# A change to a kernel

A Trainium2 kernel in raw Bass. Each change is traced through the code before it is run; then its result is given, and at the end why.

## The inputs

From the reference program:

~~~python
D_MODEL = 1024
BATCH = 1
SEQ = 128
DEPTH = 2
DEC_BATCH = 1
DEC_SEQ = 512
PAST_LEN = 128
GRID_W = 64
HEAD_DIM = 64
H_A = 4
H_B = 8
H_C = 8
KV_C = 2
NA_KH = 8
NA_KW = 16
ROPE_THETA = 10000.0
N_EXPERTS = 16
N_GROUPS = 4
EXPERTS_PER_GROUP = N_EXPERTS // N_GROUPS
TOP_K = 2
D_EXPERT = 256
Q_BLOCK = 128
N_BRANCH = 3
BRANCH_W = H_B * HEAD_DIM
LN_EPS = 1e-5
RMS_EPS = 1e-6
IN_SPLITS = (2 * H_A * HEAD_DIM, 2 * H_A * HEAD_DIM, H_A * 2 * HEAD_DIM,
             H_B * HEAD_DIM, H_B * HEAD_DIM, H_B * HEAD_DIM,
             H_C * HEAD_DIM, KV_C * HEAD_DIM, KV_C * HEAD_DIM)
V_PIECES = (2, 5, 8)
kernel_name = 'hybrid_diffusion_parallel_mixer_step'
~~~

The reference program's inputs, by name, type and shape:

~~~text
x_prompt: float32 [1, 128, 1024]
x_sample: float32 [1, 512, 1024]
c: float32 [1, 1024]
cache_a_k: float32 [1, 2, 128, 2, 4, 64]
cache_a_v: float32 [1, 2, 128, 4, 128]
cache_b_k: float32 [1, 2, 128, 8, 64]
cache_b_v: float32 [1, 2, 128, 8, 64]
cache_c_k: float32 [1, 2, 128, 2, 64]
cache_c_v: float32 [1, 2, 128, 2, 64]
c_ctx: float32 [1024]
w_mod: float32 [2, 1024, 6144]
b_mod: float32 [2, 6144]
w_in: float32 [2, 1024, 3840]
w_gate: float32 [2, 1024, 3072]
b_gate: float32 [2, 3072]
lam: float32 [2, 4, 64]
a_subln: float32 [2, 128]
rpb: float32 [2, 8, 15, 31]
c_qnorm: float32 [2, 64]
c_knorm: float32 [2, 64]
w_br: float32 [2, 3, 512, 1024]
w_o: float32 [2, 1024, 1024]
ln_g: float32 [2, 2, 1024]
ln_b: float32 [2, 2, 1024]
w_router: float32 [1024, 16]
router_bias: float32 [16]
moe_w1: float32 [2, 16, 1024, 256]
moe_w3: float32 [2, 16, 1024, 256]
moe_w2: float32 [2, 16, 256, 1024]
~~~

## The kernel

This version passes the check below. Parts that the changes do not touch are left out, as marked.

~~~python
import math
import numpy as np
import concourse.bass as bass
from concourse import mybir
from contextlib import ExitStack
D = 1024
KB = D // 128
DEPTH = 2
LAT = 4
NT = LAT + 1
CTX = LAT
TOK = NT * 128
# ... lines 13 to 130 left out
def build_kernel(nc, A, OUT):
# ... lines 132 to 141 left out
    with ctx:
# ... lines 143 to 204 left out
        lnst = area(26112, 16 * NT).rearrange("p (t a) -> p t a", t=NT)
# ... lines 206 to 209 left out
        h2 = area(13824, 2048).rearrange("p (s n) -> p s n", s=2)
        SH = area(15872, 2048).rearrange("p (v n) -> p v n", v=2)
        SC = area(24064, 2048).rearrange("p (v n) -> p v n", v=2)
# ... lines 213 to 244 left out
        def raw_logits(t):
            return ps[:, 5, 128:128 + NE] if t == CTX else ps[:, 4, NE * t:NE * t + NE]
# ... lines 247 to 289 left out
        h_out = [sem("expert_inputs_stored_0"), sem("expert_inputs_stored_1")]
# ... lines 291 to 297 left out
        v_h2, v_rt, v_hot, v_idx, v_nmr = sem("h2_ready"), sem("chosen_ready"), sem("slot_onehot_ready"), sem("slot_tokens_ready"), sem("mean_ready")
# ... lines 299 to 313 left out
        g_rs, g_mb, g_zero = sem("rstd_ready"), sem("bias_masked"), sem("kT_zeroed")
# ... lines 315 to 320 left out
            def step(self, ins, s, wait=True):
                ins.then_inc(s, 1)
                self.n[s.num] = self.n.get(s.num, 0) + 1
                if wait:
                    self.eng.wait_ge(s, self.n[s.num])
# ... lines 326 to 330 left out
        def kept_bank(layer, i):
            return 5 if layer == 0 and i == CTX else bank_of(i)
# ... lines 333 to 342 left out
        NEW_K = [i for i, (br, c, t) in enumerate(PU) if t == CTX and CHUNK_TYPE[c] in ("k", "kv") and not turned(c)]
# ... lines 344 to 390 left out
        def further_ranks(ch, j):
# ... lines 392 to 397 left out
            ch.step(nc.vector.tensor_scalar(rk, rk, ovf[:, 1, col], None, ALU.subtract), v_chain)
        def half_stats(ch, t, n):
            ch.step(nc.vector.bn_stats(lnst[:, t, 6 * n:6 * n + 6], x[:, t, 512 * n:512 * n + 512]), v_chain)
        def whole_stats(ch, t):
            ch.step(nc.vector.bn_aggr(lnst[:, t, 12:14], lnst[:, t, 0:12]), v_chain)
            ch.step(nc.vector.tensor_scalar(small[:, 32 + t:33 + t], lnst[:, t, 13:14], LN_EPS, None, ALU.add), v_lnv)
        def scale_power(pool, ch, t):
            pool.wait_ge(v_lnv, t + 1)
            ch.step(nc.gpsimd.tensor_tensor(lnst[:, t, 15:16], small[:, 32 + t:33 + t], half[:, 0:1], ALU.pow), g_rs)
# ... lines 407 to 477 left out
        for layer in range(DEPTH):
# ... lines 479 to 481 left out
            with nc.Block(no_gpsimd_drain=True) as block:
# ... lines 483 to 518 left out
                def _(pool):
# ... lines 520 to 543 left out
                    for br in range(3):
                        ns, vw = (4, 512) if br < 2 else (2, 128)
                        if br:
                            pool.wait_ge(pe_pv, ITEMS * br)
                        elif layer:
                            for t in range(NT):
                                pool.wait_ge(a_n, t + 1)
                            pool.dma_start(A["x_state"].rearrange("t p n -> p t n"), x[:]).then_inc(x_out, 16)
                        pool.dma_start(KT[:, 0:ns, 640:768], A["cache_kT"][layer, br][:, 0:ns, :]).then_inc(cache_k_in, 16)
                        pool.dma_start(V[:, 5, 0:vw], A["cache_v"][layer, br][:, 0:vw]).then_inc(cache_v_in, 16)
                        if br == 1:
                            if layer == 0:
                                pool.wait_ge(consts_in, 16 * len(names))
                            load_bias(0)
                            for lo in MB_ZERO:
                                ch.step(nc.gpsimd.memset(MB[:, :, lo:lo + 128], 0.0), g_zero)
                            if layer == 0:
                                zero_row = y_all[ZERO_ROW:ZERO_ROW + 1, :].rearrange("r (p n) -> (r p) n", p=8)
                                pool.dma_start(zero_row, MB[0:8, 0, MB_ZERO[0]:MB_ZERO[0] + 128]).then_inc(zero_out, 16)
                            for g in range(LAT):
                                masked_bias(0, g)
                            load_bias(1)
                        for c in CHUNKS[br]:
                            if c in (6, 7):
                                for t in range(NT):
                                    pool.wait_ge(v_sq, 5 + 5 * (c - 6) + t + 1)
                                    nh = 8 if c == 6 else 2
                                    powers(small[:, 8:8 + nh], small[:, 0:nh])
                            i = PU.index((br, c, CTX))
                            typ = CHUNK_TYPE[c]
                            if typ == "k" and turned(c):
                                pool.wait_ge(a_copy, AU.index(PU.index((br, c, units(c) - 1))) + 1)
                                pool.dma_start(OUT["bk"][layer].rearrange("p (b t) -> p b t", b=4), KT[:, :, LTOK:TOK]).then_inc(new_k_out, 16)
                                pool.wait_ge(new_k_out, 16 * (br + 1))
                            elif typ in ("k", "kv"):
                                q = QU.index(i)
                                if i in DU:
                                    pool.wait_ge(v_unit, DU.index(i) + 1)
                                else:
                                    pool.wait_ge(a_copy, AU.index(i) + 1)
                                if typ == "k":
                                    pool.dma_start(OUT["ak"][layer], tok[:, q % 2, 0:512]).then_inc(new_k_out, 16)
                                else:
                                    pool.dma_start(OUT["ck"][layer].rearrange("t (h d) -> t h d", h=2),
                                                   tok[:, q % 2, 0:256].rearrange("p (h a d) -> p h a d", h=2, a=2)[:, :, 0, :]).then_inc(new_k_out, 16)
                                pool.wait_ge(new_k_out, 16 * (br + 1))
                            if typ in ("v", "kv"):
                                pool.wait_ge(a_copy, AU.index(i) + 1)
                                pool.dma_start(OUT[("av", "bv", "cv")[br]][layer], V[:, CTX, 0:vw]).then_inc(new_v_out, 16)
                                pool.wait_ge(new_v_out, 16 * (br + 1))
                        if br == 0:
                            for u in range(5):
                                pool.wait_ge(v_sq, u + 1)
                                powers(small[:, 8:12], small[:, 0:4])
                        if br == 1:
                            for b in range(1, 4):
                                for g in range(LAT):
                                    masked_bias(b, g)
                                if b < 3:
                                    load_bias(b + 1)
                    pool.wait_ge(pe_pv, 3 * ITEMS)
                    pool.dma_start(rows[:], A["rows"][layer]).then_inc(rows_in, 16)
                    pool.wait_ge(mrow_out, 16 * 2 * STRIPS)
                    def spread(dst, q, s):
                        for v in range(2):
                            pool.dma_start(dst[:, v, :], A["mrows"][v, q].partition_broadcast(128)).then_inc(s, 16)
                    spread(G1, 0, g1_in)
                    if not last_layer:
                        pool.wait_ge(pe_mod, 5)
                    spread(SH, 1, g_in)
                    spread(SC, 2, g_in)
                    if not last_layer:
                        pool.wait_ge(v_z, 3 * KB)
                        pool.dma_start(par[:], A["par"][layer + 1]).then_inc(next_par_in, 16)
# ... lines 618 to 623 stand in the diff
                    pool.wait_ge(h_out[0], 16 * ((NT + 1) // 2))
                    pool.wait_ge(h_out[1], 16 * (NT // 2))
                    def gather_weights(e):
                        if e >= 3:
                            pool.wait_ge(v_y, e - 2)
                        pool.indirect_dma_start(out=slot_w[:, e, :], out_offset=None, in_=A["comb"],
                                                in_offset=bass.IndirectOffsetOnAxis(ap=idx[:, e:e + 1], axis=0)).then_inc(wg_in[e % 3], 16)
                    for e in range(NB):
                        pool.wait_ge(v_idx, e + 1)
                        if e >= 3:
                            pool.wait_ge(pe_xg, e - 2)
                        gather(e, e % 3)
                        if e == 2:
                            pool.wait_ge(v_h2, NT)
                            spread(G2, 3, g2_in)
                            pool.wait_ge(w_out, 16)
                        for n in range(3) if e == 2 else range(e, e + (e > 2)):
                            gather_weights(n)
                    for n in range(3):
                        pool.wait_ge(wg_in[n], 16 * len(range(n, NB, 3)))
                    for s in (cache_k_in, cache_v_in):
                        pool.wait_ge(s, 48)
                    pool.wait_ge(bias_in, 16 * 4)
                    pool.wait_ge(rows_in, 16)
                    if layer == 0:
                        pool.wait_ge(count_in, 16)
                        pool.wait_ge(consts_in, 16 * len(names))
                    pool.wait_ge(g_in, 16 * 4)
                    pool.wait_ge(g1_in, 16 * 2)
                    if layer:
                        pool.wait_ge(x_out, 16)
                    if not last_layer:
                        pool.wait_ge(next_par_in, 16)
                    pool.wait_ge(g2_in, 32)
                    for s in range(3):
                        pool.wait_ge(xg_in[s], 16 * len(range(s, NB, 3)))
                    if layer == 0:
                        pool.wait_ge(zero_out, 16)
                    pool.dma_reset(all_sems)
                    if last_layer:
                        for n in range(2):
                            pool.wait_ge(y_out[n], 16 * stores(layer, NE, n))
                        pool.wait_ge(v_x, NT)
                        pool.wait_ge(v_yrow, 2)
                        for t in range(EARLY):
                            fetch_last(pool, t)
                        pool.wait_ge(v_ov, 1)
                @block.tensor
                def _(pe):
                    piece, owed, waited = [0], [0], set()
                    by_pe = [i for i in range(n_pieces) if not summed_by_dve(layer, i)]
                    def take(kind, j=0):
                        i = by_pe[piece[0] + j]
                        assert pieces[i][1][0] == kind, (pieces[i], kind)
                        if i not in waited and i >= (PRELOADED if layer else 0):
                            waited.add(i)
                            pe.wait_ge(full[slot_of(layer, i)], 16 * loads_by(layer, i))
                        return ring[:, slot_of(layer, i), :]
                    def used(n):
                        owed[0] += n
                        piece[0] += n
                    def mm(out, w, m, start, stop, frees=True, **kw):
                        ins = nc.tensor.matmul(out, w, m, start=start, stop=stop, **kw)
                        if frees and owed[0]:
                            owed[0] -= 1
                            ins.then_inc(freed, 1)
                        return ins
                    n_mod = [0]
                    def mod_piece(n, ahead):
                        if n == 0 and n_mod[0]:
                            pe.wait_ge(a_mod, n_mod[0])
                        w = take("mod", ahead)
                        for j in range(STRIPS):
                            ins = mm if j < STRIPS - 1 else nc.tensor.matmul
                            last = ins(ps[32 * j:32 * j + 32, 6, :], cs[:, 2 * n + j // 2, :], w[:, 512 * j:512 * j + 512],
                                       start=n == 0, stop=n == KB // 2 - 1)
                        if n == KB // 2 - 1:
                            last.then_inc(pe_mod, 1)
                            n_mod[0] += 1
                    def sum_partials(g, acc):
                        pe.wait_ge(v_freed, KB * g)
                        if n_mod[0]:
                            pe.wait_ge(a_mod, n_mod[0])
                        for v in range(2):
                            for j in range(STRIPS):
                                last = nc.tensor.matmul(ps[32 * j:32 * j + 32, 6, :], unit_col[:, v, :], acc[v][:, 512 * j:512 * j + 512],
                                                        start=v == 0, stop=v == 1)
                        last.then_inc(pe_mod, 1)
# ... lines 712 to 727 left out
                    if layer == 0:
# ... lines 729 to 740 left out
                        transpose_x(CTX, 0)
                        pe.wait_ge(a_raw, NT)
                    def transpose_unit(q):
# ... lines 744 to 748 left out
                        if layer == 0 and q == 1:
                            pe.wait_ge(a_copy, AU.index(CTX) + 1)
# ... lines 751 to 756 left out
                    def first_units(h):
                        for t in range(NT):
                            if t == CTX:
# ... lines 760 to 775 left out
                    def project(br):
                        for n, c in enumerate(CHUNKS[br]):
                            if layer == 0 and br == 0 and n == 0:
                                for h in range(2):
                                    first_units(h)
                                continue
                            if layer and br == 0 and n == 0:
                                transpose_x(0, 4)
                            for t in range(units(c)):
# ... lines 785 to 793 left out
                                for k in range(KB):
# ... lines 795 to 804 left out
                                    if turned(c):
# ... lines 806 to 808 left out
                                        continue
# ... lines 810 to 847 left out
                    def scores(br, i):
                        if i == 0:
# ... lines 850 to 852 left out
                            for b in range(4):
                                for a in range(2):
                                    last = score_tile(br, b, a, CTX, ps[:, 2 * a, 128 * b:128 * b + 128], 512, 128)
# ... lines 856 to 901 left out
                    def mix_values(br, i):
# ... lines 903 to 907 left out
                        if i == 0:
                            for b in range(4):
                                if br == 0:
                                    last = nc.tensor.matmul(ps[:, 5, 128 * b:128 * b + 128], PT[:, 0, 128 * b:128 * b + 128],
                                                            V[:, CTX, 128 * b:128 * b + 128], start=True, stop=True)
                                else:
                                    for a in range(2):
                                        vh = 2 * b + a if br == 1 else b // 2
                                        last = nc.tensor.matmul(ps[64 * a:64 * a + 64, 5, 128 * b:128 * b + 128], V[:, CTX, 64 * vh:64 * vh + 64],
# ... lines 917 to 1005 left out
                    def router_strips(t):
                        for r in range(2):
                            pe.wait_ge(a_h2T, t + 1 + (t == CTX and r == 1))
                            if r == 0 and t:
                                pe.wait_ge(a_strip, t)
                            for j in range(STRIPS):
                                k = STRIPS * r + j
                                last = mm(ps[32 * j:32 * j + 32, 5, 0:128], wr_gain[:, int(t == CTX), k, :], hT[:, k, 128 * t:128 * t + 128],
# ... lines 1014 to 1128 left out
                def _(act):
# ... lines 1130 to 1148 left out
                    def modulate(t, first=0):
                        v = int(t == CTX)
# ... lines 1151 to 1158 left out
                    def norm_tile(t):
                        act.wait_ge(v_nmr, t + 1)
                        ch.step(nc.scalar.activation(x[:, t, :], x[:, t, :], ACT.Identity, scale=lnst[:, t, 15:16], bias=lnst[:, t, 14:15]), a_n)
                    if layer == 0:
# ... lines 1163 to 1168 left out
                        for t in range(NT):
                            if t == CTX:
# ... lines 1171 to 1173 left out
                        for h in range(2):
# ... lines 1175 to 1177 left out
                            modulate(CTX, KB // 2 * h)
# ... lines 1179 to 1198 left out
                    def project(br):
                        if br == 2:
                            act.wait_ge(new_k_out, 32)
                        for c in CHUNKS[br]:
                            for t in range(units(c)):
# ... lines 1204 to 1207 left out
                                if i in AU:
# ... lines 1209 to 1225 left out
                                    elif CHUNK_TYPE[c] in ("v", "kv"):
                                        if t == CTX and br:
# ... lines 1228 to 1251 left out
                            filled = upto
                            keep_unit(q)
                    def gates(br, hs):
                        for h in hs:
                            m, part = divmod(h, 2)
                            if br == 0 and h == 0:
                                act.wait_ge(v_lam, 3)
                            if br == 2 and h == 0:
                                act.wait_ge(v_z, 2 * KB)
                            if layer and br == 1 and h == 0:
                                act.wait_ge(x_out, 16)
                            act.wait_ge(pe_gate, 16 * br + h + 1)
                            ch.step(nc.scalar.activation(sg[br][:, m, 320 * part:320 * part + 320], ps[:, 6 + part, 0:320], ACT.Tanh,
                                                         scale=0.5, bias=bgate[:, 8 * br + m:8 * br + m + 1]), a_sg)
                    def exps(br, i):
                        act.wait_ge(v_max, max_done(br, i))
                        if i == 0:
                            ch.step(nc.scalar.activation(P[:, 0, :, 0:512], P[:, 0, :, 0:512], ACT.Exp), a_exp)
                            return
                        if i >= 2:
                            act.wait_ge(pe_pt, probs_ready(br, i - 2, chunks(br, i - 2) - 1))
                        n = 2 * (i % 8)
                        w = width(br, lat(i)[1])
                        for a in range(2):
                            dst = P[:, i % 2, a, 0:w]
                            src = dst if br == 1 else pair_score[:, a, :]
                            ins = nc.scalar.activation(dst, src, ACT.Exp, bias=nmax[:, n + a:n + a + 1], accum_out=rsum[:, n + a:n + a + 1])
                        ch.step(ins, a_exp)
                    def keep_probs(br, i, cs_):
                        for c in cs_:
                            act.wait_ge(pe_pt, probs_ready(br, i, c))
                            if c == 0 and i:
                                act.wait_ge(pe_pv, item(br, i))
                            if i and br == 0:
                                dst, src = PT[:, 0, :], flat(3, 640)
                            else:
                                w = 512 if i == 0 or br == 2 else width(br, lat(i)[1])
                                dst, src = PT[:, c, 0:w], ps[:, 3 + c, 0:w]
                            ch.step(nc.scalar.copy(dst, src), a_pt)
                    def keep_out(u):
                        act.wait_ge(pe_at, u + 1)
                        src = ps[:, 3, :]
                        dst = oT[:, :, 512:640] if u == 0 else oT[:, u - 1, 0:512]
                        ch.step(nc.scalar.copy(dst, src.rearrange("p (b t) -> p b t", b=4) if u == 0 else src), a_oT)
                    def attend(br):
                        for s in range(SLOT_COUNT):
                            if s:
                                gates(br, halves(br, s, 0))
                            if s:
                                keep_probs(br, s - 1, range(min(chunks(br, s - 1), 2)))
                            if s < ITEMS:
                                exps(br, s)
                            gates(br, [h for at in range(3) for h in halves(br, s, at) if s == 0 or at])
                            if br == 0 and s >= 3 and unit_done(s - 3) is not None:
                                keep_out(unit_done(s - 3))
                        if br == 0:
                            keep_out(4)
                    for br in range(3):
                        project(br)
                        if br == 2:
                            act.wait_ge(mrow_out, 16 * 2 * STRIPS)
                            for v in range(2):
                                with nc.allow_non_contiguous_dma(reason="columns of two rows"):
                                    act.dma_start(cols2[:, v], A["mrows"][v, 1:3].rearrange("q (k p) -> p q k", p=128)).then_inc(cols_in, 16)
                        attend(br)
                        if layer == 0 and br == 0:
                            for lo in range(NE + 1, NE + EXTRA, 4):
                                n = min(4, NE + EXTRA - lo)
                                act.dma_start(A["y_rows"][lo:lo + n], A["x"][0:n]).then_inc(y_init, 16)
                    def keep_strips(t):
                        act.wait_ge(pe_strip, t + 1)
                        if t >= 2:
# ... lines 1324 to 1330 stand in the diff
                    act.wait_ge(v_z, 3 * KB)
                    for t in range(NT):
                        act.dma_start(x[:, t, :], (A["x_state"] if layer else A["x"])[t]).then_inc(xt_in[t], 16)
                    for t in range(NT - 1):
                        store_h2(t)
                        act.wait_ge(pe_hT, 2 * t + 2)
                        ch.step(nc.scalar.copy(hT[:, :, 128 * t:128 * t + 128], flat(6, 1024).rearrange("p (k t) -> p k t", k=KB)), a_h2T)
                        if t:
                            keep_strips(t - 1)
                    keep_strips(NT - 2)
                    for n in range(2):
                        act.wait_ge(pe_hT, 2 * NT - 1 + n)
                        ch.step(nc.scalar.copy(hT[:, 4 * n:4 * n + 4, 128 * CTX:128 * CTX + 128], ps[:, 6 + n, :].rearrange("p (k t) -> p k t", k=4)), a_h2T)
                    keep_strips(NT - 1)
                    act.wait_ge(v_logit, 4)
                    ch.step(nc.scalar.activation(route[:, 0], logit, ACT.Tanh, scale=0.5), a_rt)
                    store_h2(NT - 1)
                    def keep_tokens(e):
                        act.wait_ge(pe_xg, e + 1)
                        if e >= 2:
                            act.wait_ge(pe_h, e - 1)
                        ch.step(nc.scalar.copy(xgT[:, e % 2].rearrange("p k t -> p (k t)"), flat(2, 1024)), a_xg)
                    def store_output(e):
                        act.wait_ge(v_y, e + 1)
                        act.dma_start(A["y_rows"][e], ysb[:, e % 2, :]).then_inc(y_out[e % 2], 16)
                    keep_tokens(0)
                    act.wait_ge(v_w, 1)
                    act.dma_start(A["comb"].rearrange("(t p) e -> p t e", p=128), route[:, 7]).then_inc(w_out, 16)
                    gates_ready = 2 + 10 + 2 + (2 if layer else 0)
                    for e in range(NB):
                        if e + 1 < NB:
                            keep_tokens(e + 1)
                        if e:
                            store_output(e - 1)
                        act.wait_ge(pe_h, e + 1)
                        if e:
                            act.wait_ge(v_he, e)
                        ch.step(nc.scalar.activation(sig.rearrange("p m t -> p (m t)"), ps[:, e % 2, 0:256], ACT.Tanh, scale=0.5), a_esg)
                        slot_gate(act, ch, e, gates_ready)
                    if not last_layer:
                        store_output(NB - 1)
                    else:
                        act.wait_ge(v_ov, 1)
                @block.vector
                def _(dve):
                    ch = Chain(dve)
                    V_ = nc.vector
                    def lambdas():
                        lv = lam.rearrange("p (a b n) -> p a b n", a=2, b=2)
                        lp = tmpA[:, 0:128].rearrange("p (a n) -> p a n", a=2)
                        ch.step(V_.tensor_tensor(lp, lv[:, :, 0], lv[:, :, 1], ALU.mult), v_lam)
                        ch.step(V_.reduce_sum(small[:, 0:2], lp, axis=AX.X), v_lam)
                        dve.wait_ge(a_lam, 1)
                        ch.step(V_.tensor_tensor(nlam[:], small[:, 3:4], small[:, 2:3], ALU.subtract), v_chain)
                        ch.step(V_.tensor_tensor(nlam[:], nlam[:], laminit[:, 0:1], ALU.subtract), v_chain)
                        ch.step(V_.tensor_scalar(subln, subln, laminit[:, 1:2], None, ALU.mult), v_chain)
                        ch.step(V_.tensor_scalar(bgate, bgate, 0.5, None, ALU.mult), v_lam)
                    def negated_mean(t):
                        dve.wait_ge(g_rs, t + 1)
                        ch.step(V_.tensor_scalar(lnst[:, t, 14:15], lnst[:, t, 12:13], lnst[:, t, 15:16], -1.0, ALU.mult, ALU.mult), v_nmr)
                    def modulate_half(t):
                        v = int(t == CTX)
                        dve.wait_ge(pe_xT, 2 * t + 2)
                        for k in range(KB // 2, KB):
                            ch.step(V_.tensor_scalar(hT[:, k, 128 * t:128 * t + 128], ps[:, 5, 128 * (k % 4):128 * (k % 4) + 128],
                                                     modcol[:, KB + k, v:v + 1], modcol[:, k, v:v + 1], ALU.mult, ALU.add), v_hT)
                    def scale_router(v):
                        shift, scale = cols2[:, :, 0, :], cols2[:, :, 1, :]
                        if v == 0:
                            dve.wait_ge(cols_in, 32)
                            both = lambda a: a.unsqueeze(1).to_broadcast([128, 2, KB])
                            ch.step(V_.tensor_tensor(shift, shift, both(bmod[:, 3 * KB:4 * KB]), ALU.add), v_wr)
# ... lines 1403 to 1471 left out
                    def unit(i):
# ... lines 1473 to 1497 left out
                        if t == CTX:
# ... lines 1499 to 1547 left out
                    def maxima(br, i):
                        dve.wait_ge(pe_score, item(br, i) + 1)
                        if i == 0:
# ... lines 1551 to 1555 left out
                            for a in range(2):
                                ins = V_.tensor_tensor(p4[:, a], s4[:, a], m2[:, a, :].unsqueeze(2).to_broadcast([128, 4, 128]), ALU.subtract)
# ... lines 1558 to 1642 left out
                            if br == 2 and 2 <= s <= ITEMS:
                                keep_third(s - 1)
                            if s < ITEMS:
                                finish(br, s)
                            if done is not None and br == 0:
                                norm_output(done)
                            if br == 2 and not last_layer and 1 <= s < ITEMS:
                                next_partials(s)
                    for br in range(3):
                        project(br)
                        attend(br)
                        for m in range(KB):
                            if br == 2 and m in (3, 4):
                                scale_router(m - 3)
                            dve.wait_ge(a_sg, 16 * br + 2 * m + 2)
                            dve.wait_ge(pe_br, KB * br + m + 1)
                            src = flat(6 * (m % 2), 640)
                            g = sg[br][:, m, :]
                            if br == 0:
                                ch.step(V_.scalar_tensor_tensor(g, g, 1.0, src, ALU.add, ALU.mult), v_z)
                            else:
                                ch.step(V_.scalar_tensor_tensor(g, g, 1.0, src, ALU.add, ALU.mult), v_chain)
                                ch.step(V_.tensor_tensor(zT[:, m, :], zT[:, m, :], g, ALU.add), v_z)
                    dve.wait_ge(rows_in, 16)
                    dve.wait_ge(g1_in, 16 * 2)
                    for v in range(2):
                        ch.step(V_.tensor_tensor(G1[:, v, :], G1[:, v, :], rows[:, 0, :], ALU.add), v_G)
                    if layer:
                        for k in (3, 4):
                            ch.step(V_.tensor_scalar(rows[:, k, :], rows[:, k, :], ALPHA, None, ALU.mult), v_G)
                    def second_modulation():
                        dve.wait_ge(g_in, 16 * 4)
                        for v in range(2):
                            ch.step(V_.tensor_tensor(SH[:, v, :], SH[:, v, :], rows[:, 1, :], ALU.add), v_G)
                            ch.step(V_.scalar_tensor_tensor(SC[:, v, :], SC[:, v, :], 1.0, rows[:, 2, :], ALU.add, ALU.add), v_G)
                            ch.step(V_.tensor_tensor(h2[:, v, :], rows[:, 6, :], SC[:, v, :], ALU.mult), v_G)
                            ch.step(V_.tensor_tensor(SH[:, v, :], SH[:, v, :], h2[:, v, :], ALU.add), v_G)
                            ch.step(V_.tensor_tensor(SC[:, v, :], SC[:, v, :], rows[:, 5, :], ALU.mult), v_G)
                    def offset_logits(t):
                        ch.step(V_.tensor_tensor(lnst[:, t, 14:15], lnst[:, t, 12:13], lnst[:, t, 15:16], ALU.mult), v_chain)
                        ch.step(V_.scalar_tensor_tensor(logit[:, t, :], wr_sum[:, 0, 0, :], lnst[:, t, 14:15], wr_sum[:, 1, 0, :], ALU.mult, ALU.add), v_chain)
                    def latent_logits():
                        raw = route[:, 1, 0:LAT, :]
                        dve.wait_ge(pe_rt, LAT)
                        ch.step(V_.tensor_tensor(raw, ps[:, 4, 0:LAT * NE].rearrange("p (t e) -> p t e", t=LAT),
                                                 lnst[:, 0:LAT, 15:16].to_broadcast([128, LAT, NE]), ALU.mult), v_logit)
                        ch.step(V_.tensor_tensor(logit[:, 0:LAT, :], logit[:, 0:LAT, :], raw, ALU.add), v_logit)
                    def context_logits():
                        dve.wait_ge(pe_rt, NT)
                        ch.step(V_.scalar_tensor_tensor(logit[:, CTX, :], wr_sum[:, 0, 1, :], lnst[:, CTX, 12:13], raw_logits(CTX), ALU.mult, ALU.add), v_logit)
                        dve.wait_ge(g_rs, normed + NT)
                        ch.step(V_.scalar_tensor_tensor(logit[:, CTX, :], logit[:, CTX, :], lnst[:, CTX, 15:16], wr_sum[:, 1, 1, :], ALU.mult, ALU.add), v_logit)
                    def scale_h2(t):
                        ch.step(V_.scalar_tensor_tensor(h2[:, t % 2, :], h2[:, t % 2, :], lnst[:, t, 15:16], SH[:, int(t == CTX), :], ALU.mult, ALU.add), v_h2)
                    second_modulation()
                    normed = NT if layer else 0
                    for t in range(NT):
                        v = int(t == CTX)
                        dve.wait_ge(xt_in[t], 16 if layer else 32)
                        if layer:
                            ch.step(V_.tensor_tensor(x[:, t, :], x[:, t, :], rows[:, 3, :], ALU.mult), v_chain)
                            ch.step(V_.tensor_tensor(x[:, t, :], x[:, t, :], rows[:, 4, :], ALU.add), v_chain)
                        for n in range(2):
                            i = 2 * t + n
                            dve.wait_ge(pe_y, i + 1)
                            cols = slice(512 * n, 512 * n + 512)
                            ch.step(V_.scalar_tensor_tensor(yg, ps[:, out_bank(i), :], 0.5, G1[:, v, cols], ALU.mult, ALU.mult), v_chain)
                            if layer:
                                ch.step(V_.tensor_tensor(x[:, t, cols], x[:, t, cols], yg, ALU.add), v_ln)
                            else:
                                ch.step(V_.scalar_tensor_tensor(x[:, t, cols], x[:, t, cols], ALPHA, yg, ALU.mult, ALU.add), v_ln)
                            half_stats(ch, t, n)
# ... lines 1715 to 1727 stand in the diff
                            ch.step(V_.tensor_copy(wr_sum[:, 1].rearrange("p v e -> p (v e)"), ps[:, 4, 160:192]), v_chain)
                            for u in range(2):
                                offset_logits(u)
                        if t in (2, 3):
                            offset_logits(t)
                        scale_h2(t)
                    dve.wait_ge(a_rt, 1)
                    def plane(k):
                        return route[:, k]
                    def tiny(k):
                        return route[:, 18 + k // 4, :, 4 * (k % 4):4 * (k % 4) + 4]
                    def op2(dst, a, b, op):
                        ch.step(V_.tensor_tensor(dst, a, b, op), v_chain)
                    def wide(a, n):
                        return a.to_broadcast([128, NT, n])
                    turned_, selv, m_, val, gap, lost = (plane(k) for k in range(6))
                    ch.step(V_.scalar_tensor_tensor(selv, turned_, 0.5, rbias[:].unsqueeze(1).to_broadcast([128, NT, NE]), ALU.mult, ALU.add), v_chain)
                    pairs = selv.rearrange("p t (q b) -> p t q b", b=2)
                    T = [tiny(k) for k in range(8)]
                    behind, place = (plane(15).rearrange("p t e -> p (t e)")[:, 20 * k:20 * k + 20].rearrange("p (t g) -> p t g", g=4) for k in range(2))
                    more, both_of = val[:, :, 0:8], val[:, :, 8:16]
                    op2(more, pairs[:, :, :, 0], pairs[:, :, :, 1], ALU.max)
                    op2(both_of, pairs[:, :, :, 0], pairs[:, :, :, 1], ALU.add)
                    more2, both2 = (a.rearrange("p t (g q) -> p t g q", q=2) for a in (more, both_of))
                    op2(T[4], more2[:, :, :, 0], more2[:, :, :, 1], ALU.add)
                    op2(T[5], both2[:, :, :, 0], both2[:, :, :, 1], ALU.max)
                    op2(T[4], T[4], T[5], ALU.max)
                    def of4(a, d):
                        return a.unsqueeze(d).to_broadcast([128, NT, 4, 4])
                    def beaten_by(a):
                        op2(gap.rearrange("p t (c j) -> p t c j", c=4), of4(a, 2), of4(a, 3), ALU.subtract)
                        op2(lost, gap, tie[:].unsqueeze(1).to_broadcast([128, NT, 16]), ALU.is_ge)
                        return lost.rearrange("p t (c j) -> p t c j", c=4)
                    ch.step(V_.reduce_max(behind.unsqueeze(3), beaten_by(T[4]), axis=AX.X), v_chain)
                    by_group = [a.rearrange("p t (g e) -> p (t g) e", g=4) for a in (m_, selv)]
                    masks = behind.rearrange("p t g -> p (t g)").unsqueeze(2).to_broadcast([128, 4 * NT, 4])
                    ch.step(V_.scalar_tensor_tensor(by_group[0], masks, FAR, by_group[1], ALU.mult, ALU.add), v_chain)
                    ch.step(V_.reduce_max(T[1].unsqueeze(3), m_.rearrange("p t (g e) -> p t e g", g=4), axis=AX.X), v_chain)
                    ch.step(V_.reduce_sum(place.unsqueeze(3), beaten_by(T[1]), axis=AX.X), v_chain)
                    ch.step(V_.tensor_scalar(place, place, 1.5, None, ALU.is_lt), v_chain)
                    ch.step(V_.tensor_tensor(selbf[:].rearrange("p t (g e) -> p t g e", g=4), of4(place, 2), of4(behind, 3), ALU.is_gt), v_rt)
                    both, w_, rank1, rk1, er = (plane(k) for k in (6, 7, 8, 9, 11))
                    score, top = plane(0), T[7][:, :, 0:1]
                    ch.step(V_.tensor_copy(both, selbf[:]), v_chain)
                    dve.wait_ge(pe_rank, 1)
                    rank = ps[:, 4, 0:NT * NE].rearrange("p (t e) -> p t e", t=NT)
                    ch.step(V_.scalar_tensor_tensor(rk1, rank, 1.0, both, ALU.add, ALU.mult), v_chain)
                    def slot_onehot(e):
                        if e >= 2:
                            dve.wait_ge(pe_idx, e - 1)
                        if e == NE:
                            further_ranks(ch, 0)
                            ch.step(V_.tensor_tensor(hot[:, e % 2], route[:, 13, :, 0:1].to_broadcast([128, NT, 128]),
                                                     iota1[:].unsqueeze(1).to_broadcast([128, NT, 128]), ALU.is_equal), v_hot)
                            return
                        ch.step(V_.tensor_tensor(hot[:, e % 2], rk1[:, :, e:e + 1].to_broadcast([128, NT, 128]),
                                                 iota1[:].unsqueeze(1).to_broadcast([128, NT, 128]), ALU.is_equal), v_hot)
                    def slot_tokens(e):
                        dve.wait_ge(pe_idx, e + 1)
                        ch.step(V_.reduce_sum(small_i[:, 0:1], ps[:, 6, 0:2], axis=AX.X), v_chain)
                        if e == NE and last_layer:
                            block_tokens(ch, own_tokens, ps[:, 6, 0:3])
                        ch.step(V_.tensor_copy(idx[:, e:e + 1], small_i[:, 0:1]), v_idx)
                        context_flags(ch, e)
                    slot_onehot(0)
                    slot_tokens(0)
                    slot_onehot(1)
                    slot_tokens(1)
                    slot_onehot(2)
                    slot_tokens(2)
                    slot_onehot(3)
                    ch.step(V_.tensor_scalar(score, score, 0.5, 0.5, ALU.mult, ALU.add), v_chain)
# ... lines 1800 to 1836 left out
                    else:
                        delta = ovq[:, 5, 0:NE]
                        of1 = [v.rearrange("p (e b) -> p e b", b=nb)[:, :, 0] for v in (a, flag)]
                        op2(delta, of1[0], of1[1], ALU.subtract)
                        op2(delta, delta, ebase[:, 1, :], ALU.subtract)
# ... lines 1842 to 1847 left out
                    op2(T[0][:, :, 0:1], T[0][:, :, 0:1], T[0][:, :, 1:2], ALU.subtract)
# ... lines 1849 to 1864 left out
                    for e in range(NB):
# ... lines 1866 to 1884 left out
                        if 3 <= e < 3 + NT:
                            t = e - 3
                            ch.step(V_.scalar_tensor_tensor(x[:, t, :], x[:, t, :], lnst[:, t, 12:13], rows[:, 5, :], ALU.subtract, ALU.mult), v_chain)
                            ch.step(V_.scalar_tensor_tensor(x[:, t, :], x[:, t, :], lnst[:, t, 15:16], rows[:, 6, :], ALU.mult, ALU.add), v_x)
# ... lines 1889 to 2000 left out
        with nc.Block(no_gpsimd_drain=True) as block:
# ... lines 2002 to 2008 left out
            def _(pool):
                ch = Chain(pool)
                def last_power(t):
                    pool.wait_ge(f_var, t + 1)
                    ch.step(nc.gpsimd.tensor_tensor(lnst[:, t, 15:16], small[:, 32 + t:33 + t], half[:, 0:1], ALU.pow), f_rs)
# ... lines 2014 to 2035 left out
            def _(act):
                ch = Chain(act)
                def squares(t):
                    act.wait_ge(f_mean, t + 1)
                    ch.step(nc.scalar.activation(area(5120, 1024), x[:, t, :], ACT.Square, bias=lnst[:, t, 14:15], accum_out=lnst[:, t, 13:14]), f_sq)
# ... lines 2041 to 2043 left out
            def _(dve):
                ch = Chain(dve)
                def summed(t):
# ... lines 2047 to 2049 left out
                    ch.step(nc.vector.scalar_tensor_tensor(x[:, t, :], x[:, t, :], 1.0, flat(lo, 1024), ALU.mult, ALU.add, accum_out=lnst[:, t, 12:13]), f_chain)
                    ch.step(nc.vector.tensor_scalar(lnst[:, t, 14:15], lnst[:, t, 12:13], -1.0 / D, None, ALU.mult), f_mean)
                def variance(t):
                    dve.wait_ge(f_sq, t + 1)
                    ch.step(nc.vector.tensor_scalar(small[:, 32 + t:33 + t], lnst[:, t, 13:14], 1.0 / D, LN_EPS, ALU.mult, ALU.add), f_var)
                def centred(t):
                    ch.step(nc.vector.scalar_tensor_tensor(x[:, t, :], x[:, t, :], lnst[:, t, 14:15], rowsF[:, 0, :], ALU.add, ALU.mult), f_chain)
                def scaled(t):
                    dve.wait_ge(f_rs, t + 1)
                    ch.step(nc.vector.scalar_tensor_tensor(x[:, t, :], x[:, t, :], lnst[:, t, 15:16], rowsF[:, 1, :], ALU.mult, ALU.add), f_x)
# ... lines 2060 to 2234 left out
~~~

## The check

Each version is built for the chip and then run in the instruction-level simulator with its race detector on. The run must end, and the outputs must be finite and agree with the reference within bounds. A version can fail by a data race, a semaphore race, a deadlock, NaN or inf, wrong values, a read of memory that it has not written, or a refusal by the build. The simulator fills memory that was never written with NaN and refuses most reads of bytes that still belong to an earlier tile.

## Change 1, to the kernel above

~~~diff
--- before.py
+++ after.py
@@ -618,6 +618,11 @@
                     for t in range(NT):
                         pool.wait_ge(v_lnv, (NT if layer else 0) + t + 1)
                         ch.step(nc.gpsimd.tensor_tensor(lnst[:, t, 15:16], small[:, 32 + t:33 + t], half[:, 0:1], ALU.pow), g_rs)
+                    pool.wait_ge(h_out[CTX % 2], 16 * (CTX // 2))
+                    last_h2 = h2[:, CTX % 2, :]
+                    ch.step(nc.gpsimd.tensor_scalar(last_h2, x[:, CTX, :], lnst[:, CTX, 12:13], lnst[:, CTX, 15:16], ALU.subtract, ALU.mult), g_rs)
+                    ch.step(nc.gpsimd.tensor_tensor(last_h2, last_h2, SC[:, 1, :], ALU.mult), g_rs)
+                    ch.step(nc.gpsimd.tensor_tensor(last_h2, last_h2, SH[:, 1, :], ALU.add), g_rs)
                     def gather(e, s):
                         pool.indirect_dma_start(out=xg[:, s, :], out_offset=None, in_=A["h_rows"],
                                                 in_offset=bass.IndirectOffsetOnAxis(ap=idx[:, e:e + 1], axis=0)).then_inc(xg_in[s], 16)
@@ -1324,7 +1329,10 @@
                             act.wait_ge(pe_rt, t - 1)
                         ch.step(nc.scalar.copy(strips[:, t % 2, :], ps[:, 5, 0:128]), a_strip)
                     def store_h2(t):
-                        act.wait_ge(v_h2, t + 1)
+                        if t == CTX:
+                            act.wait_ge(g_rs, (NT if layer else 0) + NT + 3)
+                        else:
+                            act.wait_ge(v_h2, t + 1)
                         act.dma_start(A["h_rows"][128 * t:128 * t + 128, :], h2[:, t % 2, :]).then_inc(h_out[t % 2], 16)
                     if not last_layer:
                         keep_mod(6)
@@ -1715,13 +1723,13 @@
                         whole_stats(ch, t)
                         if t == CTX:
                             latent_logits()
+                        if t == CTX:
+                            context_logits()
+                            continue
                         if t >= 2:
                             dve.wait_ge(h_out[t % 2], 16 * (t // 2))
                         ch.step(V_.scalar_tensor_tensor(h2[:, t % 2, :], x[:, t, :], lnst[:, t, 12:13], SC[:, v, :], ALU.subtract, ALU.mult), v_chain)
-                        if t == CTX:
-                            context_logits()
-                        else:
-                            dve.wait_ge(g_rs, normed + t + 1)
+                        dve.wait_ge(g_rs, normed + t + 1)
                         if t == 1:
                             dve.wait_ge(pe_wr, 1)
                             ch.step(V_.tensor_scalar(wr_sum[:, 0].rearrange("p v e -> p (v e)"), ps[:, 4, 128:160], -1.0, None, ALU.mult), v_chain)
~~~

### Trace

1. The hunks in order.
   - Pool, after the `ALU.pow` loop: waits `h_out[0] >= 32`, then runs three instructions on `h2[:, 0, :]` that read `x[:, 4]`, `lnst[:, 4, 12]`, `lnst[:, 4, 15]`, `SC[:, 1]` and `SH[:, 1]`. Each increments `g_rs`.
   - ACT, `store_h2`: for tile 4 the wait becomes `g_rs >= 8` in layer 0 and 13 in layer 1, instead of `v_h2 >= 5`.
   - DVE tile loop: for t = 4 it runs `latent_logits`, `context_logits`, then `continue`. The `h_out` wait, the first h2 product and the closing `scale_h2(4)` are dropped for that tile.

2. Pool operands. `nc.gpsimd.tensor_scalar(last_h2, x[:, CTX, :], lnst[:, CTX, 12:13], lnst[:, CTX, 15:16], ...)` and the two `nc.gpsimd.tensor_tensor` calls after it have SBUF operands only: x, h2, SC, SH and lnst. The Trainium skill's ban on GpSimd in PSUM is not touched. `[P, 1]` scalars are used; the skill does not say more about them on GpSimd. Nothing here is shown to be refused.

3. Who writes those bytes first? DVE writes `x[:, 4]` with `v_ln` steps, then `half_stats` and `whole_stats`. `whole_stats` ends in a `v_lnv` step, and Pool waits for `v_lnv >= 5` (10 in layer 1) at t = 4. `ch.step` waits on each increment before the next DVE instruction, so SC and SH, written in `second_modulation` before the loop, are complete too. `lnst[:, 4, 15]` is Pool's own result. Does one Pool instruction wait for the one before? Consecutive Pool instructions are no barrier between Q7 cores, but `step` has `self.eng.wait_ge(s, self.n[s.num])`, so each is waited for. Closed.

4. Is slot 0 of h2 free? Tiles 0 and 2 are stored from slot 0, each adding 16 to `h_out[0]`; Pool waits for `16 * (4 // 2)` = 32, the full count of both. The DVE writes of slot 0 for t = 2 precede its store through `v_h2 >= 3`. Closed by the first added wait.

5. Does that wait form a cycle? ACT issues stores 0 to 3 in its loop, and they need `v_h2` up to 4. DVE supplies it from t = 0 to 3, needing `g_rs >= normed + t + 1`, which Pool increments before its new wait. `context_logits` needs `g_rs >= normed + 5`, also before it. The three new steps then bring `g_rs` to 8 in layer 0, which meets `store_h2(4)`. Pool's following `h_out[0] >= 48` is met by stores 0, 2 and 4, and `h_out[1] >= 32` by 1 and 3. No cycle there.

6. Do the `g_rs` thresholds get confused? The printed increments are all Pool's, in one waited chain: layer 0 gives 5 powers then 3; layer 1 gives 5, 5 and 3, so 13. ACT's 13 is the last. Consistent.

7. `v_h2` after the change. Its printed increment is in `scale_h2(t)`: `... ALU.mult, ALU.add), v_h2)`. The DVE loop has NT = 5 trips. At t = 0 it becomes 1, at t = 2 it becomes 3, at t = 3 it becomes 4. At t = 4, `continue` follows `context_logits()`, so `scale_h2(4)` is never issued. The total is 4.

8. Who still waits for 5? ACT's wait was rewritten. Pool's gather loop was not: at `e == 2` it has `pool.wait_ge(v_h2, NT)` before `spread(G2, 3, g2_in)`. It requires 5 and `v_h2` rests at 4. Could something later add one? The new Pool steps increment `g_rs`, and the remaining printed DVE lines use `v_chain`, `v_hot`, `v_idx` and others. Parts of the DVE program are left out, but the old protocol had `store_h2(t)` wait for `t + 1`, one increment per tile, which matches `scale_h2` as the sole source.

9. Is that wait reached? Pool passes `v_idx >= 1, 2, 3` as DVE runs `slot_tokens(0)` to `slot_tokens(2)`, and `gather` for e = 0, 1, 2 needs nothing new. Then Pool stops for good. The weight gathers for slots 0 to 2 come after the wait in the same Pool stream, so the expert work is never fed, and `pool.dma_reset(all_sems)` is not reached. It happens in layer 0 already.

10. Forecast. The new data accesses are ordered by `v_lnv`, `h_out[0]` and `g_rs`; no race or bad value was found before the gathers. The missing fifth `v_h2` increment holds on every schedule, so Pool should hang in layer 0 at `pool.wait_ge(v_h2, NT)`. The expected failure is a deadlock.

Verdict before the run: it deadlocks (chance of passing: 3 in 100).

### Result

The version deadlocked.

~~~text
DeadlockException: Deadlock detected!
simulate(): machine quiescent with 8 timeline(s) still parked — deadlock:
  Core 0: DVE waits for PL, PL waits for DVE.
  The program has branches, so an instruction said to be still to come may never run.
  Core 0: DVE is stuck at I-7693 (TensorTensor, kernel.py:1885): second_gate_loaded (Sem187) is 0 and must be >= 32. PL I-564 (DMACopy, kernel.py:609) would add 16, but PL is stuck at it; 3 more instructions would add to it.
  Core 0: PL is stuck at I-564 (DMACopy, kernel.py:609): h2_ready (Sem208) is 4 and must be >= 5. DVE I-15779 (TensorScalarPtr, kernel.py:1704) would add 1, but comes 1123 instructions after I-7693, where DVE is stuck; 3 more instructions would add to it.
  Core 0: PE is stuck at I-3756 (EventSemaphore, just before kernel.py:1077): slot_onehot_ready (Sem210) is 4 and must be >= 5. DVE I-7698 (TensorTensor, kernel.py:1791) would add 1, but comes 3 instructions after I-7693, where DVE is stuck; 31 more instructions would add to it.
  Core 0: ACT is stuck at I-5718 (Activation, kernel.py:465): gate_rows_kept (Sem225) is 12 and must be >= 14. DVE I-7693 (TensorTensor, kernel.py:1885) would add 1, but DVE is stuck at it; 23 more instructions would add to it.
  Core 0: SP is stuck at I-207 (DMACopy, kernel.py:495): pieces_used_by_pe (Sem120) is 49 and must be >= 50. PE I-3765 (Matmult, kernel.py:691) would add 1, but comes 7 instructions after I-3756, where PE is stuck; 130 more instructions would add to it.
~~~

## Trying a fix

Step 8 found this: `h2_ready` (`v_h2`) rests at 4 while PL needs 5 at I-564, so `second_gate_loaded` stays 0 and DVE parks. The wait must count the four DVE increments left; Pool's own `g_rs` steps already cover tile 4.

~~~diff
--- before.py
+++ after.py
@@ -640,5 +640,5 @@
                         gather(e, e % 3)
                         if e == 2:
-                            pool.wait_ge(v_h2, NT)
+                            pool.wait_ge(v_h2, NT - 1)
                             spread(G2, 3, g2_in)
                             pool.wait_ge(w_out, 16)
~~~

Four DVE increments meet the new threshold in each layer. `v_idx >= 3` puts the G2 load after the whole DVE tile loop, and Pool has waited for its own reads of SC and SH. The risk is left-out aliasing: later DVE writes could land on bytes that Pool still reads, since DVE no longer orders tile 4 itself. Layer 0 ran to the slot work with no race reported, which makes this small. A left-out `v_h2` wait is unlikely. Chance of passing: 85 in 100.

The patched version passed the check.

The run confirms that four `v_h2` counts suffice in both layers and that the kernel then ends with outputs within bounds; the patched version was not run on a chip. The patch cures the fault and gives up no part of the change. The wait is now implied by `pool.wait_ge(v_idx, e + 1)` at `e == 2`, since `slot_tokens(2)` follows the tile loop. Raising `v_h2` once more on DVE after `context_logits()` would be another place to mend. The remark on aliasing before this run was a guess at left-out lines.

## Why change 1 failed

The rule that decides the case is that a wait's count must be reachable by increments that do not themselves depend on that wait; it comes from the code and the message. Before the change, `scale_h2(t)` ran for every tile, so `NT` was both the tile count and the final count of `v_h2`. A chip would hang too: the Trainium skill's page on debugging hangs lists unsatisfiable semaphore waits as a cause (not run).

The trace in hindsight. The forecast before the change was run was right. Steps 7 and 8 decided it. Step 9 holds one false phrase, "the expert work is never fed". `gather(e, e % 3)` for e = 0, 1 and 2 comes before the wait, and ACT stands with `gate_rows_kept` at 12 needing 14. That equals `gates_ready` in layer 0, likely in `slot_gate` for slot 0, after `pe_h >= 1`. Token rows were gathered; the weight-row gathers and the gate spread were held. Step 8 rested partly on left-out DVE lines; the message settles that no further increment came before the stop. The pass of the patched version supports steps 3 to 6 in the simulator.

To carry over. When a change moves one tile's work to another engine and its increment to another semaphore, search for every wait on the old semaphore and recount it, including waits far from the moved lines.
